# A change to a kernel

A Trainium2 kernel in Tile for eight cores. Each change is traced through the code before it is run; then its result is given, and at the end why.

## The inputs

From the reference program:

~~~python
D_MODEL = 1024
BATCH = 1
SEQ = 512
DEPTH = 2
GRID_W = 64
CTX_LEN = 256
HEAD_DIM = 64
A_HEADS = D_MODEL // 128
A_KV_HEADS = A_HEADS // 4
A_GROUP = A_HEADS // A_KV_HEADS
B_HEADS = D_MODEL // 256
B_VDIM = 2 * HEAD_DIM
A_WIDTH = A_HEADS * HEAD_DIM
B_WIDTH = B_HEADS * B_VDIM
D_MIX = A_WIDTH + B_WIDTH
A_Q = A_HEADS * HEAD_DIM
A_KV = A_KV_HEADS * HEAD_DIM
B_QK = B_HEADS * 2 * HEAD_DIM
B_V = B_HEADS * B_VDIM
COL_SIZES = (A_Q, A_KV, A_KV, B_QK, B_QK, B_V)
D_IN = sum(COL_SIZES)
D_FF = ((8 * D_MODEL // 3 + 127) // 128) * 128
CONV_W = 3
Q_BLOCK = 128
ROPE_THETA = 10000.0
EPS = 1e-6
kernel_name = "hybrid_gqa_diffattn_convffn_dit"
_drawn_inputs = setup_float32
def setup_float32(seed: int = 0) -> dict:
    key = jax.random.key(0)
    ks = jax.random.split(key, 24)
    f32 = jnp.float32
    nrm = lambda k, shape, s: jax.random.normal(k, shape, f32) * s
    return {
        "x": nrm(ks[0], (BATCH, SEQ, D_MODEL), 1.0),
        "c": nrm(ks[1], (BATCH, D_MODEL), 1.0),
        "ctx": nrm(ks[2], (BATCH, CTX_LEN, D_MODEL), 1.0),
        "c_ctx": nrm(ks[3], (D_MODEL,), 1.0),
        "w_ada": nrm(ks[4], (DEPTH, D_MODEL, 6 * D_MODEL), 0.3 * D_MODEL ** -0.5),
        "b_ada": nrm(ks[5], (DEPTH, 6 * D_MODEL), 0.02),
        "g_attn": 1.0 + nrm(ks[6], (DEPTH, D_MODEL), 0.02),
        "w_in": nrm(ks[7], (DEPTH, D_MODEL, D_IN), D_MODEL ** -0.5),
        "g_qa": 1.0 + nrm(ks[8], (DEPTH, HEAD_DIM), 0.02),
        "g_ka": 1.0 + nrm(ks[9], (DEPTH, HEAD_DIM), 0.02),
        "lam_q1": nrm(ks[10], (DEPTH, HEAD_DIM), 0.1),
        "lam_k1": nrm(ks[11], (DEPTH, HEAD_DIM), 0.1),
        "lam_q2": nrm(ks[12], (DEPTH, HEAD_DIM), 0.1),
        "lam_k2": nrm(ks[13], (DEPTH, HEAD_DIM), 0.1),
        "g_sub": 1.0 + nrm(ks[14], (DEPTH, B_VDIM), 0.02),
        "w_o": nrm(ks[15], (DEPTH, D_MIX, D_MODEL), D_MIX ** -0.5),
        "g_ffn": 1.0 + nrm(ks[16], (DEPTH, D_MODEL), 0.02),
        "w_up": nrm(ks[17], (DEPTH, D_MODEL, 2 * D_FF), D_MODEL ** -0.5),
        "conv_w": nrm(ks[18], (DEPTH, CONV_W, 2 * D_FF), CONV_W ** -0.5),
        "conv_b": nrm(ks[19], (DEPTH, 2 * D_FF), 0.02),
        "w_down": nrm(ks[20], (DEPTH, D_FF, D_MODEL), D_FF ** -0.5),
        "g_final": 1.0 + nrm(ks[21], (D_MODEL,), 0.02),
    }
def setup_float32(seed=0):
    import zlib
    import numpy as np
    out = dict(_drawn_inputs(seed))
    spreads = {}
    factors = {'g_attn': 8.0,
     'g_qa': 8.0,
     'g_ka': 8.0,
     'lam_q1': 8.0,
     'lam_k1': 8.0,
     'lam_q2': 4.483,
     'lam_k2': 3.747,
     'g_sub': 8.0,
     'g_ffn': 8.0,
     'conv_b': 8.0,
     'g_final': 2.742}
    for name, (base, spread) in spreads.items():
        noise = np.random.default_rng([zlib.crc32(name.encode()), seed]).standard_normal(out[name].shape)
        drawn = base * np.exp(spread * noise) if base else spread * noise
        out[name] = __import__('jax').numpy.asarray(drawn.astype(out[name].dtype))
    for name, factor in factors.items():
        out[name] = (out[name] * factor).astype(out[name].dtype)
    return out
def setup_inputs():
    return {k: jnp.asarray(v).astype(jnp.bfloat16) for k, v in setup_float32(0).items()}
~~~

## The kernel

This version passes the check below. Parts that the changes do not touch are left out, as marked.

~~~python
import math
import numpy as np
import ml_dtypes
from concourse import mybir
import concourse.bass as bass
BF = mybir.dt.bfloat16
F32 = mybir.dt.float32
HF = mybir.dt.float16
YS = 1.0 / 16
AF = mybir.ActivationFunctionType
ALU = mybir.AluOpType
AX = mybir.AxisListType
G = [list(range(8))]
EPS = 1e-6
D = 1024
NL, NCX = 512, 256
FF = 2816
FS = 352
CT = [(0, 128), (128, 128), (256, 96)]
def input_shard_spec():
    return {}
def _tables():
# ... lines 23 to 43 left out
    col = np.tile(np.arange(64, dtype=np.float32), rows)
# ... lines 45 to 52 left out
def kernel(tc, ins, outs):
    nc = tc.nc
    out = outs[0]
    V, S, P = nc.vector, nc.scalar, nc.gpsimd
    strict, prev = [False], [None]
    class PE:
        def _do(self, f, a, k):
            i = f(*a, **k)
            if strict[0] and prev[0] is not None:
                tc.add_manual_dep(i.ins, prev[0].ins.name, mybir.DependencyInfo(
                    mybir.DependencyClass.NoSync, mybir.DependencyReason.DATA), reason="order")
            prev[0] = i
            return i
        def matmul(self, *a, **k):
            return self._do(nc.tensor.matmul, a, k)
        def transpose(self, *a, **k):
            return self._do(nc.tensor.transpose, a, k)
    T = PE()
    cbn, csn = _tables()
    cb_d = nc.inline_tensor(cbn, name="cbtab")
    cs_d = nc.inline_tensor(csn, name="cstab")
    pid = nc.sync.partition_id()
    hd = pid // 2
    half = pid & 1
# ... lines 77 to 83 left out
    with es:
# ... lines 85 to 87 left out
        def sb(name, shape, dt=BF):
            return pool.tile(shape, dt, name=name)
        def tmp(tag, shape, dt=BF, bufs=2):
            n = int(np.prod(shape[1:]))
            tg, full, nb = tag, shape, bufs
            if tag not in ("y", "ss", "pT", "aT", "dg", "dgb", "sm", "nm", "b0", "b8", "bv", "lk", "rl", "nr", "nrc", "nw"):
# ... lines 94 to 99 left out
                t = wk.tile([128, w], dt, name=tag, tag=tg, bufs=nb)
# ... lines 101 to 103 left out
                return v
            if tag in ("lk", "bv"):
                nb = 1
            return wk.tile(shape, dt, name=tag, tag=tag, bufs=nb)
        bank = pp.tile([128, 8, 512], F32, name="bank")
        nxt = [0, None]
        pinned = set()
        def psum(shape, dt, nb):
            b = nxt[0]
            while b + nb > 8 or any(x in pinned for x in range(b, b + nb)):
                b = 0 if b + nb >= 8 else b + 1
            nxt[0] = (b + nb) % 8
            nxt[1] = set(range(b, b + nb))
            v = bank[0:shape[0], b:b + nb, :].rearrange("p b f -> p (b f)")
            if dt != F32:
# ... lines 119 to 123 left out
        def ps(shape=(128, 512), dt=F32):
            return psum(shape, dt, 1)
        def psb(shape, dt=F32):
            return psum(shape, dt, 2)
# ... lines 128 to 150 left out
        def pool_op(i):
            if trig[0] is not None:
                after(i, trig[0], sync=False)
            return i
        def ld(o, i, eng=None):
            return (eng or nc.sync).dma_start(out=o, in_=i)
        def after(x, y, sync=True):
            tc.add_manual_dep(x.ins, y.ins.name, mybir.DependencyInfo(
                mybir.DependencyClass.Sync if sync else mybir.DependencyClass.NoSync, mybir.DependencyReason.DATA), reason="order")
        crows = sb("crows", [16, 128])
        ld(crows[0:8, :], ins["c"][0].rearrange("(k p) -> k p", p=128), nc.scalar)
# ... lines 162 to 175 left out
        def ldx(t):
            return ld(xt[:, t, :], ins["x"][0, t * 128:(t + 1) * 128, :] if t < 4 else ins["ctx"][0, (t - 4) * 128:(t - 3) * 128, :])
# ... lines 178 to 240 left out
        def load_o(l):
            return [ld(wo[l][:], ins["w_o"][l, :, bass.ds(pid * 128, 128)].rearrange("(k p) f -> p k f", p=128))]
        def load_u(l):
            return [ld(wu[l][:, k2 * 4:k2 * 4 + 4, gv, :],
                       ins["w_up"][l, k2 * 512:(k2 + 1) * 512, bass.ds(pid * FS + gv * FF, FS)].rearrange("(k p) f -> p k f", p=128))
                    for gv in range(2) for k2 in range(2)]
        def load_d(l):
            return [ld(wd[l][0:w, i, :], ins["w_down"][l, bass.ds(pid * FS + o, w), :]) for i, (o, w) in enumerate(CT)]
# ... lines 249 to 268 left out
        act_last = S.activation(sil[:], pr[:], AF.Silu)
        after(act_last, first_tbl, sync=False)
        silv = sil[:].rearrange("p (t k) -> p t k", t=2)
        def nl_tables(behind):
            i = nc.scalar.preload_act_table_set("natural_log_exp_and_others")
            after(i, behind, sync=False)
        nl_tables(act_last)
        def silu_tables(behind):
            i = nc.scalar.preload_act_table_set("silu_and_others")
            after(i, behind, sync=False)
        def warm(n):
            p_ = ps()
            for _ in range(n):
                T.matmul(p_[:], ident, cb[:, 0:512], start=True, stop=True)
        def bcast(dst, src, **kw):
            s = sems.pop(0)
            dst, src = (x if isinstance(x, bass.AP) else x[:] for x in (dst, src))
            n = cc.remote_dma_broadcast_einops(dst, src, remote_sem=s, **kw)
            cc.wait_inc(s, n, acquire=[dst])
            trig[0] = cc.last_trigger
        def ag(dst, src):
            n = len((src if isinstance(src, bass.AP) else src[:]).shape)
            ax = " ".join("abcd"[:n - 1])
            return bcast(dst, src, repeat=f"R p {ax} -> S p R {ax}")
        def ada(w, nj, dst, nm):
            p = ps([128, nj * 2])
            for j in range(nj):
                for k in range(8):
                    T.matmul(p[:, j * 2:j * 2 + 2], w[:, k, j * 128:(j + 1) * 128], silv[:, :, k], start=(k == 0), stop=(k == 7))
            s = sb(nm, [128, nj * 2], F32)
            ev = V.tensor_copy(s[:], p[:])
            ag(dst, s)
            return ev
        ev0 = ada(wa0, 2, e0, "se0")
        for i_ in late:
            after(i_, ev0)
        pr = ps([128, 16], BF)
        T.transpose(pr[:], rowa[:], ident[0:16, 0:16])
# ... lines 307 to 313 left out
        def mod_in(buf, lo, n):
            V.tensor_tensor(mod[:, lo:lo + n, :], buf[:].rearrange("p r (j t) -> p (r j) t", t=2),
                            bT[:, lo:lo + n].unsqueeze(2).broadcast_to([128, n, 2]), ALU.add)
# ... lines 317 to 320 left out
        def mk_sh(l, v, nm):
            t = sb(nm, [128, 8, 2], HF)
            V.tensor_copy(t[:], mod[:, l * 48 + v * 8:l * 48 + v * 8 + 8, :])
            return t
# ... lines 325 to 345 left out
        def x_tr(p_, c, t):
            T.transpose(p_[:, c % 2, t * 128:(t + 1) * 128], xnt[t // 2][:, t % 2, c * 128:(c + 1) * 128], identh[:])
        def x_ev(p_, c):
            if c % 8 in (1, 4, 7):
                S.activation(hl0[:, c, :], p_[:, c % 2, 0:512], AF.Identity, scale=gsc0[:, c, 0:1])
                S.activation(hc0[:, c, :], p_[:, c % 2, 512:768], AF.Identity, scale=gsc0[:, c, 1:2])
            else:
                V.tensor_scalar(hl0[:, c, :], p_[:, c % 2, 0:512], gsc0[:, c, 0:1], None, ALU.mult)
                V.tensor_scalar(hc0[:, c, :], p_[:, c % 2, 512:768], gsc0[:, c, 1:2], None, ALU.mult)
# ... lines 355 to 372 left out
        def rope_tabs(l):
            m_ = {}
            for nm, src, col in (("rk", rt, 2 + l), ("dk", ident, 2 + l), ("rq", rt, l), ("dq", ident, l)):
                m_[nm] = sb(f"{nm}{l}", [128, 128], HF)
                pool_op(P.tensor_scalar(m_[nm][:], src, colq[:, col:col + 1], None, ALU.mult))
            rtabs.append(m_)
# ... lines 379 to 388 left out
        def qkv_pre(l, behind=None):
            W = win[l]
# ... lines 391 to 399 left out
            if behind:
                after(ev, behind(), sync=False)
            b8 = tmp("b8", [128, 2], F32)
            V.tensor_scalar(b8[:], b0[:, 3, :], 0.125, None, ALU.mult)
            return b0, b8
        def qkv(l, hl, hc, hook=None, pre=None):
            last = l == 1
            W = win[l]
            sh = shb[l][0]
            b0, b8 = pre if pre else qkv_pre(l)
            kbs, rb = {}, {}
            def norms(sq, n, nm, pm=None, cb=None):
                pm = psb([128, 768]) if pm is None else pm
                for lo in range(0, n, 512):
                    hi = min(n, lo + 512)
                    T.matmul(pm[:, lo:hi], blk, sq[:, lo:hi], start=True, stop=True)
                lk = tmp(nm, [128, n], F32)
                S.activation(lk[:, 0:n], pm[:, 0:n], AF.Ln, bias=eps_ap)
                if cb:
                    cb()
                ex = S.activation(lk[:, 0:n], lk[:, 0:n], AF.Exp, scale=-0.5)
                if cb:
                    after(ex, nrc_op[0], sync=False)
                return lk
            def rope_b():
                pk, kb = pkb[0], kbs["b"]
                prots = [ps([128, 512]), ps([128, 256])]
                for (lo, n, bi, co, si, dst) in ((0, 512, 1, cs[:, 0, 0:512], cs[:, 1, 0:512], kTt["b"]), (512, 256, 3, cs[:, 0, 512:768], cs[:, 1, 512:768], qTt["b"])):
                    prot = prots.pop(0)
                    T.matmul(prot[:], rth[:], kb[:, lo:lo + n], start=True, stop=True)
                    t1 = tmp("t1", [128, 512], F32)
                    t2 = tmp("t2", [128, 512], F32)
                    V.scalar_tensor_tensor(t1[:, 0:n], pk[:, lo:lo + n], b0[:, bi, 0:1], co, ALU.add, ALU.mult)
                    V.tensor_tensor(t2[:, 0:n], prot[:], si, ALU.mult)
                    V.tensor_tensor(dst[:, 0:n], t1[:, 0:n], t2[:, 0:n], ALU.add)
            pkb = []
            def rope_v(a):
                kc, ks = tmp("kc", [128, 768], HF), tmp("ks", [128, 768], HF)
                V.tensor_tensor(kc[:], kbs[a][:], cs[:, 0], ALU.mult)
                V.tensor_tensor(ks[:], kbs[a][:], cs[:, 1], ALU.mult)
                rb[a] = kc, ks
            def rope_p(a, lk=None, mid=None, behind=None):
                kc, ks = rb[a]
                pr_ = psb([128, 768])
                m_ = rtabs[l]
                for lo, hi, r_, d_ in ((0, 512, "rk", "dk"), (512, 768, "rq", "dq")):
                    r_, d_ = (m_[r_][:], m_[d_][:]) if a == "a" else (rth[:], identh[:])
                    T.matmul(pr_[:, lo:hi], d_, kc[:, lo:hi], start=True, stop=False)
                    T.matmul(pr_[:, lo:hi], r_, ks[:, lo:hi], start=False, stop=True)
                if mid:
                    mid()
                if a == "a":
                    kt_ = V.tensor_tensor(kTt[a][:, 0:512], pr_[:, 0:512], lk[:, 0:512], ALU.mult)
                    if behind:
                        after(kt_, behind[0], sync=False)
                    kt_ = V.tensor_tensor(qTt[a][:, 0:256], pr_[:, 512:768], lk[:, 512:768], ALU.mult)
                    if behind:
                        after(kt_, behind[0], sync=False)
                else:
                    S.activation(kTt[a][:, 0:512], pr_[:, 0:512], AF.Copy)
                    S.activation(qTt[a][:, 0:256], pr_[:, 512:768], AF.Copy)
            for a in "ba":
                i = 0 if a == "a" else 1
                if a == "a" and last:
                    hook("mid")
                pk = psb([128, 768])
                if a == "b":
                    pkb.append(pk)
                pinned.update(nxt[1])
                if a == "a":
                    pin_ = pin_ | nxt[1]
                else:
                    pin_ = set(nxt[1])
                for k in range(8):
                    T.matmul(pk[:, 0:512], W[a + "k"][:, k, :], hl[:, k, :], start=(k == 0), stop=(k == 7))
                    if a == "a" and last and k == 4:
                        hook("mid2")
                if a == "a":
                    rope_b()
                    pinned.difference_update(pin_)
                for k in range(8):
                    T.matmul(pk[:, 512:768], W[a + "q"][:, k, :], hl[:, k, bass.ds(half_pe * 256, 256)], start=(k == 0), stop=(k == 7))
                kb = kbs[a] = tmp("kb", [128, 768], HF)
                S.activation(kb[:, 0:512], pk[:, 0:512], AF.Identity, bias=b0[:, i, 0:1])
                S.activation(kb[:, 512:768], pk[:, 512:768], AF.Identity, bias=b0[:, i + 2, 0:1])
                if a == "a":
                    sq = tmp("sqk", [128, 768])
                    S.activation(sq[:, 0:512], pk[:, 0:512], AF.Square, bias=b0[:, 0, 0:1])
                    S.activation(sq[:, 512:768], pk[:, 512:768], AF.Square, bias=b0[:, 2, 0:1])
                if a == "a":
                    rope_v(a)
            m = 256 if last else 384
            def ctx_part(a):
                i = 0 if a == "a" else 1
                pc = ps([128, 384])
                for k in range(8):
                    T.matmul(pc[:, 0:256], W[a + "k"][:, k, :], hc[:, k, :], start=(k == 0), stop=(k == 7))
                if not last:
                    for k in range(8):
                        T.matmul(pc[:, 256:384], W[a + "q"][:, k, :], hc[:, k, bass.ds(half_pe * 128, 128)], start=(k == 0), stop=(k == 7))
                if a == "b":
                    S.activation(kTt[a][:, 512:768], pc[:, 0:256], AF.Identity, bias=b0[:, 1, 1:2])
                    if not last:
                        S.activation(qTt[a][:, 256:384], pc[:, 256:384], AF.Identity, bias=b8[:, 1:2], scale=0.125)
                else:
                    cb_ = tmp("kcb", [128, 384], HF)
                    sc_ = tmp("sqc", [128, 384])
                    S.activation(sc_[:, 0:256], pc[:, 0:256], AF.Square, bias=b0[:, 0, 1:2])
                    if last:
                        S.activation(cb_[:, 0:256], pc[:, 0:256], AF.Identity, bias=b0g[:], scale=colq[:, 2 + l:3 + l])
                    else:
                        V.tensor_scalar(cb_[:, 0:256], pc[:, 0:256], b0[:, 0, 1:2], colq[:, 2 + l:3 + l], ALU.add, ALU.mult)
                    if not last:
                        S.activation(sc_[:, 256:384], pc[:, 256:384], AF.Square, bias=b0[:, 2, 1:2])
                        V.tensor_scalar(cb_[:, 256:384], pc[:, 256:384], b0[:, 2, 1:2], gq8[:, l:l + 1], ALU.add, ALU.mult)
                    def fin_():
                        lc = norms(sc_, m, "lq", pc if last else ps([128, m]))
                        V.tensor_tensor(kTt[a][:, 512:768], cb_[:, 0:256], lc[:, 0:256], ALU.mult)
                        if not last:
                            V.tensor_tensor(qTt[a][:, 256:384], cb_[:, 256:384], lc[:, 256:384], ALU.mult)
                    return fin_
            def vbias_t(pbv, t):
                for k in range(8):
                    T.matmul(pbv[:, t, :], sh[:, k, t:t + 1].broadcast_to([128, 128]), W["v"][:, k, :], start=(k == 0), stop=(k == 7))
            def vbias(ts=(0, 1)):
                bv = tmp("bv", [128, 2, 192], F32)
                pbv = ps([128, 2, 192])
                vbias_t(pbv, 0)
                if last:
                    yield
                vbias_t(pbv, 1)
                bvt.append(bv)
                if last:
                    S.activation(bv[:], pbv[:], AF.Copy)
                else:
                    V.tensor_copy(bv[:], pbv[:])
                yield
            def values(ts, late=False):
                for t in ts:
                    pv = ps([128, 2, 192])
                    for j in range(2):
                        tt = t + j
                        for k in range(8):
                            lhs = hl[:, k, tt * 128:(tt + 1) * 128] if tt < 4 else hc[:, k, (tt - 4) * 128:(tt - 3) * 128]
                            T.matmul(pv[:, j, :], lhs, W["v"][:, k, :], start=(k == 0), stop=(k == 7))
                    def ev():
                        return V.tensor_tensor(vAB[:, t:t + 2, :], pv[:], bvt[0][:, 0 if t < 4 else 1, :].unsqueeze(1).broadcast_to([128, 2, 192]), ALU.add)
                    if late:
                        return ev
                    ev()
            bvt = []
            if last:
                nst, nmul = [], []
                b0g = tmp("b8", [128, 1], F32)
                V.tensor_tensor(b0g[:], b0[:, 0, 1:2], colq[:, 2 + l:3 + l], ALU.mult)
                nxt[0] = 4
                vb = vbias()
                next(vb)
                nxt[0] = 0
                lk_ = norms(sq, 768, "lk", None, lambda: nst.append(hook("ctx")))
                next(vb)
                nxt[0] = 2
                hm = []
                def nrb_():
                    nxt[0] = 5
                    nmul.append(nst[0]())
                    hm.append(nmul[0]())
                rope_p("a", lk_, nrb_, hm)
                nxt[0] = 4
                v0 = values([0], True)
                after(v0(), hm[0], sync=False)
                nxt[0] = 6
                ctx_part("b")
                fin_ = ctx_part("a")
                nxt[0] = 0
                hb = attend_S(l, "b", 0, 2, 0, None, [0])
                fin_()
                nxt[0] = 5
                v2 = values([2], True)
                v2()
                nxt[0] = 4
                hb = attend_S(l, "b", 0, 2, 0, hb, [1])
                nxt[0] = 0
                ha = attend_S(l, "a", 0, 2, 0, None, [0], (1, 3))
                ha = attend_S(l, "a", 0, 2, 0, ha, [1], (2, 2))
                nxt[0] = 0
                aTb = attend_T(l, "b", hb, [0], 0, None, True)
                v4 = values([4], True)
                nxt[0] = 4
                attend_T(l, "b", hb, [1], 0, aTb)
                after(v4(), last_dg[0], sync=False)
                nxt[0] = 0
                aTa = attend_T(l, "a", ha, [0], 0, None, -1)
                nxt[0] = 6
                attend_T(l, "a", ha, [1], 0, aTa, -1)
                nxt[0] = 4
            else:
                ctx_part("b")
                hook("lam")
                hb = attend_S(l, "b", 0, 2, 0, None, [0])
                rope_p("a", norms(sq, 768, "lk"))
                fin_ = ctx_part("a")
                hb = attend_S(l, "b", 0, 2, 0, hb, [1])
                hook(0)
                fin_()
                next(vbias())
                ha = attend_S(l, "a", 0, 2, 0, None, [0])
                values([0])
                aTb = attend_T(l, "b", hb, [0], 0)
                values([2])
                ha = attend_S(l, "a", 0, 2, 0, ha, [1])
                values([4])
                attend_T(l, "b", hb, [1], 0, aTb)
                aTa = attend_T(l, "a", ha, [0], 0)
                hook(1)
            pb_ = attend_P(l, "b", aTb, 2, 0, alt, True)
            if not last:
                attend_T(l, "a", ha, [1], 0, aTa)
            pb_()
            attend_P(l, "a", aTa, 2, 0, alt)
            ag(ra_l[l], alt)
        force = []
        last_dg = [None]
        last_exp, last_al = [None], [None]
        def attend_S(l, a, q0, nqt, k0, st=None, qts=None, more=(0, 0)):
            kn = 768 - k0
            if st is None:
                st = {}, {}, tmp("sm", [128, 4], F32, 4), tmp("nm", [128, 4], F32, 4)
            pt, dg, sm, nm = st
            for qt in (range(nqt) if qts is None else qts):
                pss = [psb([128, kn]) for _ in range(2)]
                los = [(lo, j) for lo in range(0, kn, 512) for j in range(2)]
                if more[0]:
                    los = [(lo, 0) for lo in range(0, kn, 512)] * more[0] + [(lo, 1) for lo in range(0, kn, 512)] * more[1]
                for lo, j in los:
                    hi = min(kn, lo + 512)
                    r = slice(j * 64, j * 64 + 64)
                    mm = T.matmul(pss[j][:, lo:hi], qTt[a][r, q0 + qt * 128:q0 + (qt + 1) * 128], kTt[a][r, k0 + lo:k0 + hi], start=True, stop=True)
                    if force:
                        after(mm, force.pop(), sync=False)
                for j in range(2):
                    x = qt * 2 + j
                    V.reduce_max(nm[:, x:x + 1], pss[j][:], axis=AX.X, negate=True)
                    pt[j, qt] = tmp("pT", [128, 768], HF, 8)
                    last_exp[0] = S.activation(pt[j, qt][:, 0:kn], pss[j][:], AF.Exp, bias=nm[:, x:x + 1], accum_out=sm[:, x:x + 1])
                V.reciprocal(sm[:, qt * 2:qt * 2 + 2], sm[:, qt * 2:qt * 2 + 2])
                for j in range(2):
                    x = qt * 2 + j
                    if a == "b" and j == 1:
                        dg[j, qt] = tmp("dgb", [128, 128], BF, 2)
                        (P if nqt == 2 else V).tensor_scalar(dg[j, qt][:], ident, sm[:, x:x + 1], nlam[:, l:l + 1], ALU.mult, ALU.mult)
                    else:
                        dg[j, qt] = tmp("dg", [128, 128], HF, 6)
                        last_dg[0] = (V if a == "a" or nqt == 1 else P).tensor_scalar(dg[j, qt][:], ident, sm[:, x:x + 1], None, ALU.mult)
            return st
        def attend_O(l, a, ptdg, q0, nqt, k0, dst):
            attend_P(l, a, attend_T(l, a, ptdg, range(nqt), k0), nqt, k0, dst)
        def attend_T(l, a, ptdg, qts, k0, aT=None, ev=False):
            pt, dg = ptdg[0:2]
            nk = 6 - k0 // 128
            if aT is None:
                aT = {j: tmp("aT", [128, 6, 256], HF if a == "a" else BF, 3) for j in range(2 if a == "a" else 1)}
            for qt in qts:
                for j in aT:
                    p_ = psb([128, nk, 128])
                    for i in range(nk):
                        c = i * 128
                        if a == "a":
                            T.matmul(p_[:, i, :], pt[j, qt][:, c:c + 128], dg[j, qt][:], start=True, stop=True)
                        else:
                            T.matmul(p_[:, i, :], pt[0, qt][:, c:c + 128], dg[0, qt][:], start=True, stop=False)
                            T.matmul(p_[:, i, :], pt[1, qt][:, c:c + 128], dg[1, qt][:], start=False, stop=True)
                    o_ = aT[j][:, 0:nk, qt * 128:(qt + 1) * 128]
                    if (j == 1) ^ bool(ev):
                        V.tensor_copy(o_, p_[:])
                    else:
                        S.activation(o_, p_[:], AF.Copy)
            return aT
        def attend_P(l, a, aT, nqt, k0, dst, split=False):
            qn = nqt * 128
            kts = list(range(k0 // 128, 6))
            nk = len(kts)
            if a == "a":
                po = ps([128, qn])
                for j in range(2):
                    for i, kt in enumerate(kts):
                        T.matmul(po[j * 64:(j + 1) * 64, :], vAB[:, kt, 0:64], aT[j][:, i, 0:qn], start=(i == 0), stop=(i == nk - 1))
                S.activation(dst[:, 0, :], po[:], AF.Copy)
            else:
                po = ps([128, qn])
                pin_ = nxt[1]
                for i, kt in enumerate(kts):
                    T.matmul(po[:], vAB[:, kt, 64:192], aT[0][:, i, 0:qn], start=(i == 0), stop=(i == nk - 1))
                sq = tmp("sqd", [128, 256])
                S.activation(sq[:, 0:qn], po[:], AF.Square)
                pm = ps([128, qn])
                if split:
                    pin_ = nxt[1] | pin_
                    pinned.update(pin_)
                def tail():
                    if split:
                        pinned.difference_update(pin_)
                    T.matmul(pm[:], o128[:], sq[:, 0:qn], start=True, stop=True)
                    rs = tmp("rsd", [128, 256], F32)
                    S.activation(rs[:, 0:qn], pm[:], AF.Ln, bias=eps_ap)
                    last_exp[0] = S.activation(rs[:, 0:qn], rs[:, 0:qn], AF.Exp, scale=-0.5)
                    last_al[0] = V.scalar_tensor_tensor(dst[:, 1, :], po[:], gsub[:, l:l + 1], rs[:, 0:qn], ALU.mult, ALU.mult)
                if split:
                    return tail
                tail()
        def wo_proj(l, buf, o, n, t):
            ph = [ps([128, 256]) for _ in range(n // 256)]
            for lo in range(0, n, 256):
                for c in range(8):
                    h, ab = c % 4, c // 4
                    w_ = 2 if n == 256 else 1
                    r0 = 2 * h + lo // 256
                    T.matmul(ph[lo // 256][:], wo[l][:, c, :], buf[:, r0:r0 + w_, ab, :], start=(c == 0), stop=(c == 7))
                V.scalar_tensor_tensor(xres[:, o + lo:o + lo + 256], ph[lo // 256][:], own[l][:, 2, t:t + 1], xres[:, o + lo:o + lo + 256], ALU.mult, ALU.add)
        def send_y(o, n, scale, hdst, sdst, nm):
            sq = tmp("sqy", [128, 512])
            y = tmp("y", [128, n], HF)
            for lo in range(0, n, 256):
                S.activation(sq[:, lo:lo + 256], xres[:, o + lo:o + lo + 256], AF.Square)
                V.tensor_scalar(y[:, lo:lo + 256], xres[:, o + lo:o + lo + 256], scale, None, ALU.mult)
            return lambda: send_b(n, sq, y, hdst, sdst)
        def send_b(n, sq, y, hdst, sdst):
            m = n // 128
            p_ = ps([128, m])
            for t in range(m):
                T.matmul(p_[:, t:t + 1], sq[:, t * 128:(t + 1) * 128], ones[:, 0:1], start=True, stop=True)
            s_ = tmp("ss", [128, m], F32)
            V.tensor_copy(s_[:], p_[:])
            ag(sdst, s_)
            ag(hdst, y)
        I32 = mybir.dt.int32
        def rsqrt_ms(o, ss, p, m):
            x, y, a = (tmp("nw", [128, 4], F32, 6) for _ in range(3))
            x, y, a = x[0:p, 0:m], y[0:p, 0:m], a[0:p, 0:m]
            V.tensor_scalar(x, ss, 1.0 / D, EPS, ALU.mult, ALU.add)
            V.tensor_scalar(y.bitcast(I32), x.bitcast(I32), 1, None, ALU.logical_shift_right)
            V.tensor_scalar(y.bitcast(I32), y.bitcast(I32), -1, 0x5F3759DF, ALU.mult, ALU.add)
            for it in range(3):
                V.tensor_tensor(a, y, y, ALU.mult)
                V.scalar_tensor_tensor(a, a, -0.5, x, ALU.mult, ALU.mult)
                V.scalar_tensor_tensor(o if it == 2 else y, a, 1.5, y, ALU.add, ALU.mult)
        nr_op, nrc_op = [None], [None]
        def norm_in(hb, st, n, newton=False, behind=(), staged=False):
            m = n // 128
            r_ = tmp("nr", [128, 4], F32)
# ... lines 750 to 759 left out
            def stage_b():
                p_ = ps([128, n])
                for t in range(m):
                    mm = T.matmul(p_[:, t * 128:(t + 1) * 128], rc_[:, t:t + 1].broadcast_to([128, 128]), identh[:], start=True, stop=True)
                    if t == 0 and behind:
                        after(mm, behind[0], sync=False)
                        if len(behind) > 1:
                            after(f_, behind[1], sync=False)
                rb_ = tmp("nrb", [128, 512], HF)
                last_exp[0] = S.activation(rb_[:, 0:n], p_[:], AF.Copy)
                def stage_c():
                    for k in range(8):
                        i_ = V.tensor_tensor(hb[:, k, :], hb[:, k, :], rb_[:, 0:n], ALU.mult)
                    return i_
                return stage_c
# ... lines 775 to 786 left out
            S.activation(pbs[:, 0:8], pb0[:, 0:8], AF.Copy)
            S.activation(pbs[0:96, 8:12], pb0[0:96, 8:12], AF.Copy)
            return lambda: ffn_bias_b(l, pbs, bf, fx)
        def ffn_bias_b(l, pb0, bf, fx):
            for i, (o, w) in enumerate(CT):
                pv_ = pb0[0:w, i * 4:i * 4 + 4].rearrange("p (g t) -> p g t", g=2)
                cvv = cv[0:w, i, l * 8:l * 8 + 8].rearrange("p (g k) -> p g k", g=2)
                f_ = V.tensor_tensor(bf[0:w, i], pv_, wsum[0:w, i, l * 2:l * 2 + 2].unsqueeze(2).broadcast_to([w, 2, 2]), ALU.mult)
                if l == 1:
                    after(f_, last_al[0], sync=False)
                V.tensor_tensor(bf[0:w, i], bf[0:w, i], cvv[:, :, 3:4].broadcast_to([w, 2, 2]), ALU.add)
                for e, tap in enumerate((0, 2)):
                    V.scalar_tensor_tensor(fx[0:w, i, :, :, e], pv_, -1.0, cvv[:, :, tap:tap + 1].broadcast_to([w, 2, 2]), ALU.mult, ALU.mult)
            return bf, fx
        def up(l, src, n, t, c0, bf, fx, tiles=(0, 1, 2), mid=None):
            for i in tiles:
                o, w = CT[i]
                cs_ = []
                for gv in range(2):
                    p_ = psb([128, n]) if gv == 0 else ps([128, n])
                    for k in range(8):
                        mu = T.matmul(p_[0:w, :], wu[l][:, k, gv, o:o + w], src[:, k, :], start=(k == 0), stop=(k == 7))
                        if uforce:
                            after(mu, uforce.pop(), sync=False)
                    if mid and gv == 1:
                        mid()
                        mid = None
                    q_ = (l * 2 + gv) * 4
                    a_ = tmp(f"cva{gv}", [128, 512], F32)
                    S.activation(a_[0:w, 0:n], p_[0:w, :], AF.Identity, scale=cv[0:w, i, q_ + 1:q_ + 2], bias=bf[0:w, i, gv, t:t + 1])
                    V.scalar_tensor_tensor(a_[0:w, 1:n], p_[0:w, 0:n - 1], cv[0:w, i, q_:q_ + 1], a_[0:w, 1:n], ALU.mult, ALU.add)
                    V.scalar_tensor_tensor(a_[0:w, 0:n - 1], p_[0:w, 1:n], cv[0:w, i, q_ + 2:q_ + 3], a_[0:w, 0:n - 1], ALU.mult, ALU.add)
                    V.tensor_tensor(a_[0:w, 0:n:n - 1], a_[0:w, 0:n:n - 1], fx[0:w, i, gv, t, :], ALU.add)
                    cs_.append(a_)
                g_ = tmp("sg", [128, 512])
                sl = S.activation(g_[0:w, 0:n], cs_[0][0:w, 0:n], AF.Silu)
                last_act[0] = V.tensor_tensor(act[0:w, i, c0:c0 + n], g_[0:w, 0:n], cs_[1][0:w, 0:n], ALU.mult)
            return sl
        dforce = []
        uforce = []
        last_act = [None]
        def down(l, c0, n, sd, rbuf, mid=None, pre=None):
            pgs = {}
            def part(c, ts):
                pg = pgs.setdefault(c, None) or psb([128, 2, 512])
                pgs[c] = pg
                for cc_ in range(2):
                    for i in ts:
                        o, w = CT[i]
                        md = T.matmul(pg[:, cc_, 0:n], wd[l][0:w, i, (c + cc_) * 128:(c + cc_ + 1) * 128], act[0:w, i, c0:c0 + n], start=(i == 0), stop=(i == 2))
                return pg, md
            part(0, (0, 1))
            part(2, (0, 1))
            for c in range(0, 8, 2):
                pg, md = part(c, (2,) if c < 4 else (0, 1, 2))
                if c == 4 and pre:
                    pre()
                if mid or c % 4 == (2 if pre else 0):
                    ev = S.activation(sd[:, c:c + 2, :], pg[:, :, 0:n], AF.Copy)
                else:
                    ev = V.tensor_copy(sd[:, c:c + 2, :], pg[:, :, 0:n])
                if pre and c >= 4:
                    after(ev, (nr_op if c == 4 else nrc_op)[0], sync=False)
                if c == 4 and mid:
                    mid(md)
            bcast(rbuf, sd, rearrange="R p S f -> S p R f")
        def reduce_in(l, c0, n, rbuf, t):
            ph = [ps([128, 256]) for _ in range(n // 256)]
            for lo in range(0, n, 256):
                for r_ in range(8):
                    T.matmul(ph[lo // 256][:], ident, rbuf[:, r_, lo:lo + 256], start=(r_ == 0), stop=(r_ == 7))
                x_ = xres[:, c0 + lo:c0 + lo + 256]
                V.scalar_tensor_tensor(x_, ph[lo // 256][:], own[l][:, 5, t:t + 1], x_, ALU.mult, ALU.add)
        hp = tc.high_priority
        pr = ps([128, 18], BF)
        T.transpose(pr[:], rowf[:], ident[0:18, 0:18])
        colf = sb("colf", [128, 18], F32)
        V.tensor_copy(colf[:], pr[:])
        modv = mod[:].rearrange("p (l v c) t -> p l v c t", l=2, v=6)
        own, gsc = [], []
        def late_mod(l):
            o = sb(f"own{l}", [128, 6, 2], F32)
            V.tensor_copy(o[:], modv[:, l, :, bass.ds(pid_v, 1), :].squeeze(2))
            gw = sb(f"gown{l}", [128, 2], F32)
            V.tensor_copy(gw[:, 0:1], cola[:, bass.ds(pid_v + 8 * l, 1)])
            V.tensor_copy(gw[:, 1:2], colf[:, bass.ds(pid_v + 8 * l, 1)])
            g_ = sb(f"gsc{l}_", [128, 2, 2], F32)
            for i, v in enumerate((1, 4)):
                V.tensor_scalar(g_[:, i, :], o[:, v, :], 1.0, gw[:, i:i + 1], ALU.add, ALU.mult)
            V.tensor_scalar(g_[:], g_[:], YS, None, ALU.mult)
            own.append(o)
            gsc.append(g_)
        xres = sb("xres", [128, 768], F32)
        nlam, gsub = sb("nlam", [128, 2], F32), sb("gsub", [128, 2], F32)
        def lambdas():
            lam = sb("lam", [128, 2, 2], F32)
            lprod = tmp("lprod", [128, 512], F32)[:, 0:256].rearrange("p (a l d) -> p a l d", a=2, l=2)
            lmv = lamv[:].rearrange("p (a b) l d -> p a b l d", b=2)
            V.tensor_tensor(lprod, lmv[:, :, 0], lmv[:, :, 1], ALU.mult)
            V.reduce_sum(lam[:], lprod, axis=AX.X)
            S.activation(lam[:], lam[:], AF.Exp)
            lam_init = [0.8 - 0.6 * math.exp(-0.3 * l) for l in range(2)]
            V.tensor_tensor(nlam[:], lam[:, 1, :], lam[:, 0, :], ALU.subtract)
            for l in range(2):
                V.tensor_scalar(nlam[:, l:l + 1], nlam[:, l:l + 1], -lam_init[l], None, ALU.add)
                V.tensor_scalar(gsub[:, l:l + 1], colf[:, 16 + l:17 + l], 1.0 - lam_init[l], None, ALU.mult)
        def hook0(step):
            if step == "lam":
                return lambdas()
            if step == 0:
                ada(wa1, 4, e1, "se1")
                load_d(1)
                return
            p = psb([128, 768], BF)
            for t in range(6):
                T.transpose(p[:, t * 128:(t + 1) * 128], xo[:, t, :], ident)
            S.activation(xres[:], p[:], AF.Copy)
            ada(wa2, 6, e2, "se2")
            rope_tabs(1)
        strict[0], prev[0] = True, None
        qkv(0, hl0, hc0, hook0)
        mod_in(e1, 16, 32)
        shb[0][1] = mk_sh(0, 3, "sh01")
        late_mod(0)
        ac = sb("ac", [128, 2, 128], HF)
        hb = attend_S(0, "b", 256, 1, 512)
        warm(5)
        cv = sb("cv", [128, 3, 16], F32)
        wsum = sb("wsum", [128, 3, 4], F32)
        for i, (o, w) in enumerate(CT):
            p = ps([128, 16], BF)
            T.transpose(p[0:w, :], crow[:, o:o + w], ident[0:16, 0:16])
            V.tensor_copy(cv[0:w, i, :], p[0:w, :])
            cvv = cv[0:w, i, :].rearrange("p (g k) -> p g k", k=4)
            V.tensor_reduce(wsum[0:w, i, :], cvv[:, :, 0:3], axis=AX.X, op=ALU.add)
        bf0, fx0 = ffn_bias(0)()
        warm(4)
        with hp():
            wo_proj(0, ra_l[0], 0, 512, 0)
            sy = send_y(0, 512, gsc[0][:, 1, 0:1], h_l[0], st_l[0], "l0")
        warm(4)
        aTb = attend_T(0, "b", hb, [0], 512)
        ha = attend_S(0, "a", 256, 1, 512)
        with hp():
            sy()
        warm(3)
        aTa = attend_T(0, "a", ha, [0], 512)
        attend_P(0, "b", aTb, 1, 512, ac)
        attend_P(0, "a", aTa, 1, 512, ac)
        ag(ra_c, ac)
        warm(6)
        with hp():
            g1 = norm_in(h_l[0], st_l[0], 512)
            silu_tables(last_exp[0])
        for i_ in load_win(1):
            after(i_, g1)
        warm(3)
        up(0, h_l[0], 512, 0, 0, bf0, fx0, (0,))
        wo_proj(0, ra_c, 512, 256, 1)
        sy = send_y(512, 256, gsc[0][:, 1, 1:2], h_c[0], st_c[0], "c0")
        sl = up(0, h_l[0], 512, 0, 0, bf0, fx0, (1, 2), sy)
        for i_ in load_u(1):
            after(i_, sl)
        mod_in(e2, 48, 48)
        shb[1][0] = mk_sh(1, 0, "sh10")
        shb[1][1] = mk_sh(1, 3, "sh11")
        late_mod(1)
        down(0, 0, 512, sdl, rd_l, lambda md: norm_in(h_c[0], st_c[0], 256, True, (md, last_act[0])))
        up(0, h_c[0], 256, 1, 512, bf0, fx0, (0, 1))
        with hp():
            reduce_in(0, 0, 512, rd_l, 0)
            sy = send_y(0, 512, gsc[1][:, 0, 0:1], h_l[1], st_l[1], "l1")
        sl = up(0, h_c[0], 256, 1, 512, bf0, fx0, (2,))
        with hp():
            sy()
        nl_tables(sl)
        fb1 = [ffn_bias(1)]
        nst = []
        down(0, 512, 256, sdc, rd_c, None, lambda: nst.append(norm_in(h_l[1], st_l[1], 512, staged=True)))
        nmul = nst[0]()
        pre1 = qkv_pre(1, nmul)
        syc = []
        def hook1(step):
            if step == "mid":
                with hp():
                    reduce_in(0, 512, 256, rd_c, 1)
                    syc.append(send_y(512, 256, gsc[1][:, 0, 1:2], h_c[1], st_c[1], "c1"))
            elif step == "mid2":
                with hp():
                    syc[0]()
            elif step == "ctx":
                with hp():
                    return norm_in(h_c[1], st_c[1], 256, staged=True)
        qkv(1, h_l[1], h_c[1], hook1, pre1)
        def gate_wd():
            g2r = wa0[:, 4:8, :].bitcast(HF).rearrange("p (h a) (b f) -> p h (a b) f", h=2, b=2)
            for hh in range(2):
                p_ = ps([128, 4, 128])
                for c in range(4):
                    dgt = tmp("dgt", [128, 128], HF)
                    f_ = V.tensor_scalar(dgt[:], ident, mod[:, 48 + 40 + hh * 4 + c, 0:1], None, ALU.mult)
                    after(f_, last_al[0], sync=False)
                    T.matmul(p_[:, c, :], ones[:], dgt[:], start=True, stop=True)
                S.activation(g2r[:, hh], p_[:], AF.Copy)
            return g2r
        def gate_b(g2r):
            wdg = wd[1].bitcast(HF)
            for i, (o, w) in enumerate(CT):
                pool_op(P.tensor_tensor(wdg[0:w, i, :], wd[1][0:w, i, :], g2r[0:w].rearrange("p a b c -> p (a b c)"), ALU.mult))
            return wdg
        g2r_ = gate_wd()
        bf1, fx1 = fb1[0]()
        warm(8)
        with hp():
            wo_proj(1, ra_l[1], 0, 512, 0)
            send_y(0, 512, gsc[1][:, 1, 0:1], h_l[2], st_l[2], "l2")()
            xs = sb("xs", [128, 8, 64])
            V.tensor_copy(xs[:].rearrange("p s (u a) -> p s u a", u=4), xres[:, 0:512].rearrange("p (u s a) -> p s u a", u=4, s=8))
            bcast(rrx, xs, rearrange="R p S f -> S p R f")
            wdg = gate_b(g2r_)
            warm(6)
            norm_in(h_l[2], st_l[2], 512)
            silu_tables(last_exp[0])
        warm(3)
        nl_tables(up(1, h_l[2], 512, 0, 0, bf1, fx1))
        sfv = wu[0][:].rearrange("p k g f -> p (k g f)")
        fin = []
        nxt[0] = (nxt[0] + nxt[0] % 2) % 8
        for q in range(2):
            p_ = ps([64, 512])
            pinned.update(nxt[1])
            for r_ in range(8):
                T.matmul(p_[r_ // 4 * 32:r_ // 4 * 32 + 32, r_ % 4 * 128:r_ % 4 * 128 + 128], rrx[:, r_, q * 32:q * 32 + 32], ident, start=(r_ % 4 == 0), stop=False)
            fin.append(p_)
        sds, pgs = [], {}
        def fpart(q, u, ts):
            if (q, u) not in pgs:
                pgs[q, u] = psb([128, 2, 512])
            pg = pgs[q, u]
            tk = slice((q * 2 + u) * 128, (q * 2 + u + 1) * 128)
            for i in ts:
                w = CT[i][1]
                for nh in range(2):
                    T.matmul(pg[:, nh, :], act[0:w, i, tk], wdg[0:w, i, nh * 512:(nh + 1) * 512], start=(i == 0), stop=(i == 2))
            return pg
# ... lines 1032 to 1046 left out
        for q in range(2):
            p_ = fin[q]
            for u in range(2):
                for nh in range(2):
                    T.matmul(p_[nh * 32:nh * 32 + 32, :], selv[:, u, 0:32], rf[q][:, u, nh * 512:nh * 512 + 512], start=False, stop=(u == 1))
            j = tmp("fj", [64, 512], F32)
            S.activation(j[:], p_[:], AF.Square, accum_out=fss[:, q:q + 1])
            pt_ = ps([64, 1])
            T.matmul(pt_[:], pair[:], fss[:, q:q + 1], start=True, stop=True)
            S.activation(fss[:, 2 + q:3 + q], pt_[:], AF.Ln, scale=1.0 / D, bias=epst[0:64, 0:1])
            S.activation(fss[:, 2 + q:3 + q], fss[:, 2 + q:3 + q], AF.Exp, scale=-0.5)
            V.scalar_tensor_tensor(fo[:, q, :], p_[:], fss[:, 2 + q:3 + q], gfin[:], ALU.mult, ALU.mult)
            ag(ro[q], fo[:, q, :])
            for nh in range(2):
                for u in range(2):
                    (nc.sync if u == 0 else nc.scalar).dma_start(out=ov[q * 2 + u][:, :, nh * 512:nh * 512 + 512], in_=ro[q][nh * 32 + u * 16:nh * 32 + u * 16 + 16])
~~~

## The check

Each version is built for the chip and then run in the instruction-level simulator with its race detector on. The run must end, and the outputs must be finite and agree with the reference within bounds. A version can fail by a data race, a semaphore race, a deadlock, NaN or inf, wrong values, a read of memory that it has not written, or a refusal by the build. The simulator fills memory that was never written with NaN and refuses most reads of bytes that still belong to an earlier tile. Tile gives a tile its slot at its first write; tiles of one tag take their slots in the order in which the code first writes them, while other ready work may be reordered; a deadlock over slots is found when the kernel is built.

## Change 1, to the kernel above

~~~diff
--- before.py
+++ after.py
@@ -588,33 +588,49 @@
                 nxt[0] = 4
                 attend_T(l, "b", hb, [1], 0, aTb)
                 after(v4(), last_dg[0], sync=False)
-                nxt[0] = 0
+                nxt[0] = 6
                 aTa = attend_T(l, "a", ha, [0], 0, None, -1)
-                nxt[0] = 6
+                nxt[0] = 2
                 attend_T(l, "a", ha, [1], 0, aTa, -1)
                 nxt[0] = 4
             else:
+                nxt[0] = 6
                 ctx_part("b")
+                nxt[0] = 0
+                hb = attend_S(l, "b", 0, 2, 0, None, [0], (0, 0))
+                nxt[0] = 4
+                rope_p("a", norms(sq, 768, "lk"))
                 hook("lam")
-                hb = attend_S(l, "b", 0, 2, 0, None, [0])
-                rope_p("a", norms(sq, 768, "lk"))
+                nxt[0] = 4
+                hb = attend_S(l, "b", 0, 2, 0, hb, [1], (1, 1))
+                nxt[0] = 0
                 fin_ = ctx_part("a")
-                hb = attend_S(l, "b", 0, 2, 0, hb, [1])
+                nxt[0] = 2
+                next(vbias())
                 hook(0)
+                nxt[0] = 1
                 fin_()
-                next(vbias())
+                nxt[0] = 4
                 ha = attend_S(l, "a", 0, 2, 0, None, [0])
+                nxt[0] = 3
                 values([0])
+                nxt[0] = 0
+                ha = attend_S(l, "a", 0, 2, 0, ha, [1], (1, 1))
+                nxt[0] = 4
                 aTb = attend_T(l, "b", hb, [0], 0)
-                values([2])
-                ha = attend_S(l, "a", 0, 2, 0, ha, [1])
-                values([4])
+                v2 = values([2], True)
+                v4 = values([4], True)
+                after(v2(), last_dg[0], sync=False)
+                v4()
+                nxt[0] = 0
                 attend_T(l, "b", hb, [1], 0, aTb)
-                aTa = attend_T(l, "a", ha, [0], 0)
+                nxt[0] = 2
+                aTa = attend_T(l, "a", ha, [0], 0, None, -1)
                 hook(1)
+                nxt[0] = 6
+                attend_T(l, "a", ha, [1], 0, aTa, -1)
+                nxt[0] = 2
             pb_ = attend_P(l, "b", aTb, 2, 0, alt, True)
-            if not last:
-                attend_T(l, "a", ha, [1], 0, aTa)
             pb_()
             attend_P(l, "a", aTa, 2, 0, alt)
             ag(ra_l[l], alt)
@@ -904,6 +920,7 @@
             ada(wa2, 6, e2, "se2")
             rope_tabs(1)
         strict[0], prev[0] = True, None
+        nxt[0] = 0
         qkv(0, hl0, hc0, hook0)
         mod_in(e1, 16, 32)
         shb[0][1] = mk_sh(0, 3, "sh01")
~~~

### Trace

1. The diff, hunk by hunk.
 - Hunk 1, `last` branch: the bank starts before the two `attend_T(l, "a", ...)` calls become 6 and 2 (were 0 and 6).
 - Hunk 1, `else` branch (layer 0): bank starts are set by hand. `attend_S` "b" [0], `norms` and `rope_p` come before `hook("lam")`, `vbias` before `hook(0)`, and `attend_S` "a" [1] before `attend_T` "b" [0]. `values([2])` and `values([4])` become late evacuations with an `after` on `last_dg[0]`. The "a" [0] and [1] `attend_T` calls take `ev=-1`, and the [1] call moves ahead of `attend_P`. Touched: all eight PSUM banks, tags pT, dg, dgb, sm, nm, aT, and the tiles `nlam`, `vAB`, `alt`.
 - Hunk 2: `nxt[0] = 0` before `qkv(0, ...)`.

2. Layer 1 banks. `attend_T` "b" [1] starts at 4 and takes 4,5. v4 was allocated after `attend_T` "b" [0] took 0,1, so it sits in bank 2, and `v4()` reads it before any bank is retaken. The new start 6 gives "a" [0] banks 6,7 for j=0 and 0,1 for j=1. Start 2 gives "a" [1] banks 2,3 and 4,5. Each `p_` is copied by the next traced instruction, so each reuse comes behind its reader in program order, and Tile draws its edges from that order. `attend_P` then starts at 4. This hunk closes.

3. Hunk 2. `qkv_pre` is partly left out, so the bank after it is not known. In the loop over "ba", `pinned.update(nxt[1])` holds both `pk` pairs until `rope_b` has read the first, and `prots` must avoid both. After the loop every `pk` has been read by its `S.activation` lines. No bank is live into the `else` branch, whatever the start.

4. Layer 0 banks, by hand:
 - `ctx_part("b")`: bank 6, read by its two activations.
 - `attend_S` "b" [0]: 0,1 and 2,3, read by `reduce_max` and Exp.
 - `norms`: 4,5. `rope_p`: 6,7, read by two multiplies.
 - `attend_S` "b" [1]: 4,5 and 6,7. `ctx_part("a")`: bank 0. `vbias`: 2. `ada` in `hook(0)`: 3. `fin_`: 1.
 - `attend_S` "a" [0]: 4 to 7. `values([0])`: 3. `attend_S` "a" [1]: 0 to 3.
 - `attend_T` "b" [0]: 4,5. v2: 6. v4: 7, both read before the next allocation.
 - `attend_T` "b" [1]: 0,1. "a" [0]: 2,3 and 4,5. `hook(1)`: transposes in 6,7, `ada` in 0. "a" [1]: 6,7 and 0,1.
 - `attend_P` "b": 2 and 3. `attend_P` "a": 4.
 No bank is rewritten in program order before its reader. The Trainium skill's PSUM page makes two engines on one bank × quadrant an error; here the one `bank` tile carries the dependencies, and each pair overlaps in a tracked bank.

5. `more=(1, 1)`: `los` becomes (0,0),(512,0),(0,1),(512,1), each once with `start=True, stop=True`. The 768 columns of both j are covered. For `(0, 0)`, `if more[0]` is false and the old order stays.

6. Slots. Are pT's 8 buffers enough now that "a" [1] precedes the first `attend_T`? Four `attend_S` trips write two tiles each: 8. Tag dg takes 1+1 for "b" and 2+2 for "a", 6 of 6; dgb takes 2 of 2. Tag aT takes 1 for "b" and 2 for "a", 3 of 3. The next writers come after all the readers, so no PE instruction in the strict order waits on a slot released behind it.

7. `after(v2(), last_dg[0], sync=False)`: `last_dg[0]` was last set in `attend_S` "a" [1], with `(V if a == "a" ...)`, so both ends are on VectorE and the edge points backwards in program order. `bvt[0]` exists because `next(vbias())` precedes it. `ev` closes over its own `t` and `pv`, so v2 and v4 do not mix.

8. `ev=-1`: `(j == 1) ^ bool(ev)` gives VectorE for j=0 and ScalarE for j=1. Both may read PSUM. `pb_` is built after all of `aTa`, and `pinned` is released in `tail`. Nothing is lost by the moved call.

9. Moved `hook("lam")`: which reads crossed it? `hook0("lam")` returns `lambdas()`, which writes `nlam` in `V.tensor_tensor(nlam[:], lam[:, 1, :], lam[:, 0, :], ALU.subtract)` and then adds `-lam_init[l]`. It also writes `gsub`. The first attention call after the change is `attend_S(l, "b", 0, 2, 0, None, [0], (0, 0))`, and it precedes the hook. With a="b", nqt=2, qt=0, j=1, x=1 it runs
 `(P if nqt == 2 else V).tensor_scalar(dg[j, qt][:], ident, sm[:, x:x + 1], nlam[:, l:l + 1], ALU.mult, ALU.mult)`.
 That reads `nlam[:, 0:1]`.

10. Does any earlier line write `nlam`? The tile is made in `nlam, gsub = sb("nlam", ...), sb("gsub", ...)`, after `late_mod` is defined. From there to `qkv(0, hl0, hc0, hook0)` every line is printed, and the only writes stand inside `lambdas`, reached only through step "lam". `ada`, `load_d` and `rope_tabs` do not touch it. Before the change the hook stood directly ahead of this call; now `attend_S`, `norms` and `rope_p` stand between.

11. Could the scheduler repair it by running `lambdas` first? Dependencies follow traced order: the GpSimd read comes first and the VectorE write second, so the only edge is write after read, which holds the write behind the read. At the read, `nlam` has had no first write, hence no contents of its own. `gsub` is read first in `tail`, after the hook, and is fine; "b" [1] also reads `nlam` after the hook.

12. Weighing. The banks, slots and late evacuations hold. The one fault is the read of `nlam` in the first layer-0 "b" block, ahead of its only writer; it is certain on every schedule. If the read were allowed through, NaN would enter `dgb` and then the "b" attention output, but the unwritten read comes first. The forecast is a failure by a read of memory never written.

Verdict before the run: it reads memory that it has not written, or goes out of bounds (chance of passing: 3 in 100).

### Result

The version read memory that it had not written, or went out of bounds.

~~~text
concourse.bass_interp.WorkerFailure: Worker process crashed during simulation: 1 (exit code 1), 2 (exit code 1), 3 (exit code 1), 4 (exit code 1), 5 (exit code 1), 6 (exit code 1), 7 (exit code 1), 8 (exit code 1)
Worker 1 raised RuntimeError: Attempt to read data for sbuf tensor nlam_374 (id: 85) accessed memory that's uninitialized
(The other workers' errors are in this exception's `raised`, and on stderr.)
~~~

## Trying a fix

Steps 9 to 11 found this fault: the unwritten `nlam_374` in worker 1's message is the `nlam` of step 9. A repair must run `hook("lam")` before the first layer-0 "b" `attend_S`; moving it up keeps the new bank plan. No other printed read precedes that hook.

~~~diff
--- before.py
+++ after.py
@@ -598,8 +598,8 @@
                 ctx_part("b")
                 nxt[0] = 0
+                hook("lam")
                 hb = attend_S(l, "b", 0, 2, 0, None, [0], (0, 0))
                 nxt[0] = 4
                 rope_p("a", norms(sq, 768, "lk"))
-                hook("lam")
                 nxt[0] = 4
                 hb = attend_S(l, "b", 0, 2, 0, hb, [1], (1, 1))
~~~

With `lambdas` traced first, the GpSimd read of `nlam` becomes a read after write and waits for VectorE. The hook takes no PSUM bank and issues no matmul, so the hand-set starts and the PE order stay. Its `lprod` tile returns to its place before `norms`. pT stays at 8 of 8 and dg at 6 of 6. The remaining risk is a slot or ordering fault that the early crash hid, likely small. Chance of passing: 88 in 100.

The patched version passed the check.

The run confirms the order of write and read; the patched version was not run on a chip. The patch cures the fault and adds no order beyond what the read needs. It gives up one part of the change, the place of `hook("lam")` behind `rope_p`. A line directly after `ctx_part("b")` would serve as well. The bank starts passed together with the rest, and no run tested them alone.

## Why change 1 failed

The rule, from the code and the message, is that for most readers, the GpSimd `tensor_scalar` here among them, a tile must be written in traced order before its first reader, since a write traced later can only wait behind the read. Before the change, the hook's place directly ahead of the first "b" `attend_S` protected these lines.

By the code a chip would be harmed too (not run): the `dgb` tile for `qt` 0 would be scaled by stale bytes, giving wrong "b" attention output.

The trace in hindsight. The forecast was right. Steps 9 to 11 decided it and hold. The recount of banks (for example 6,7 and 0,1, then 2,3 and 4,5, in layer 1) and of slots (pT 8, dg 6, dgb 2, aT 3) agrees with the code. Step 2 slips, harmlessly, where it says that `v4()` reads "before any bank is retaken": `attend_T` "b" [1] takes 4,5 first, and what holds is that v4's own bank 2 is not retaken before `v4()`. Step 1 slips too, where it gives both late evacuations of layer 0 an `after` on `last_dg[0]`: the diff adds it to `v2()` alone, as step 7 has it, and `v4()` stands bare. Step 10 rests on printed lines, while `qkv_pre` and `tmp`, which run before the read, are partly left out; the message settles that neither wrote what was read. The new bank starts of both layers, the late evacuations and the `ev=-1` copies, closed in steps 2 and 4 to 8, stand in the patched version, which passed the check. No second fault showed.

To carry over. When a reordering moves a hook or helper call past other calls, list each tile it writes and check that every reader of those tiles, including scalar operands inside called functions, is still traced after it.
